# A change to a kernel

A Trainium2 kernel in raw Bass. Each change is traced through the code before it is run; then its result is given, and at the end why.

## The inputs

From the reference program:

~~~python
D_MODEL = 2048
BATCH = 1
SEQ = 256
DEPTH = 1
EPS = 1e-6
Q_BLOCK = 128
NEG = -1e30
MLA_HEADS = 8
MLA_Q_RANK = 512
MLA_KV_RANK = 256
MLA_NOPE = 128
MLA_ROPE = 64
MLA_V = 128
ROPE_THETA = 10000.0
NSA_HEADS = 16
NSA_KV_GROUPS = 2
NSA_HPG = NSA_HEADS // NSA_KV_GROUPS
NSA_DK = 64
NSA_DV = 64
CMP_LEN = 32
CMP_STRIDE = 16
CMP_HIDDEN = 256
SEL_LEN = 64
SEL_TOPK = 16
WINDOW = 512
FORCE_BONUS = 1e4
NSA_KV_WIDTH = NSA_KV_GROUPS * (NSA_DK + NSA_DV)
MIX_WIDTH = MLA_HEADS * MLA_V + NSA_HEADS * NSA_DV
MLP_HIDDEN = 4 * D_MODEL
IN_SIZES = (MLA_Q_RANK, MLA_KV_RANK, MLA_ROPE, NSA_HEADS * NSA_DK,
            NSA_KV_WIDTH, NSA_KV_WIDTH, NSA_KV_WIDTH, 3 * NSA_HEADS)
IN_WIDTH = sum(IN_SIZES)
kernel_name = "hybrid_mla_nsa_block"
_drawn_inputs = setup_inputs
def setup_inputs(seed: int = 0) -> dict:
    key = jax.random.key(seed)
    ks = jax.random.split(key, 24)
    f32 = jnp.float32
    def w(k, shape, fan_in):
        return jax.random.normal(k, shape, f32) * (fan_in ** -0.5)
    def gain(k, shape):
        return 1.0 + 0.02 * jax.random.normal(k, shape, f32)
    L = DEPTH
    return {
        "x": jax.random.normal(ks[0], (BATCH, SEQ, D_MODEL), f32),
        "positions": jnp.broadcast_to(jnp.arange(SEQ, dtype=jnp.int32), (BATCH, SEQ)),
        "attn_norm_w": gain(ks[1], (L, D_MODEL)),
        "w_in": w(ks[2], (L, D_MODEL, IN_WIDTH), D_MODEL),
        "mla_q_norm_w": gain(ks[3], (L, MLA_Q_RANK)),
        "mla_w_uq": w(ks[4], (L, MLA_Q_RANK, MLA_HEADS * (MLA_NOPE + MLA_ROPE)), MLA_Q_RANK),
        "mla_kv_norm_w": gain(ks[5], (L, MLA_KV_RANK)),
        "mla_w_ukv": w(ks[6], (L, MLA_KV_RANK, MLA_HEADS * (MLA_NOPE + MLA_V)), MLA_KV_RANK),
        "cmp_pos_k": 0.1 * jax.random.normal(ks[7], (L, CMP_LEN, NSA_DK), f32),
        "cmp_pos_v": 0.1 * jax.random.normal(ks[8], (L, CMP_LEN, NSA_DV), f32),
        "cmp_w1_k": w(ks[9], (L, CMP_LEN * NSA_DK, CMP_HIDDEN), CMP_LEN * NSA_DK),
        "cmp_w2_k": w(ks[10], (L, CMP_HIDDEN, NSA_DK), CMP_HIDDEN),
        "cmp_w1_v": w(ks[11], (L, CMP_LEN * NSA_DV, CMP_HIDDEN), CMP_LEN * NSA_DV),
        "cmp_w2_v": w(ks[12], (L, CMP_HIDDEN, NSA_DV), CMP_HIDDEN),
        "mla_out_norm_w": gain(ks[13], (L, MLA_HEADS * MLA_V)),
        "nsa_out_norm_w": gain(ks[14], (L, NSA_HEADS * NSA_DV)),
        "w_o": w(ks[15], (L, MIX_WIDTH, D_MODEL), MIX_WIDTH),
        "mlp_norm_w": gain(ks[16], (L, D_MODEL)),
        "w_up": w(ks[17], (L, D_MODEL, MLP_HIDDEN), D_MODEL),
        "w_down": w(ks[18], (L, MLP_HIDDEN, D_MODEL), MLP_HIDDEN),
        "final_norm_w": gain(ks[19], (D_MODEL,)),
    }
def setup_inputs(seed=0):
    import zlib
    import numpy as np
    out = dict(_drawn_inputs(seed))
    spreads = {}
    factors = {'mla_q_norm_w': 5.986,
     'mla_kv_norm_w': 3.747,
     'cmp_pos_k': 8.0,
     'mla_out_norm_w': 5.162,
     'nsa_out_norm_w': 5.519,
     'mlp_norm_w': 3.818,
     'final_norm_w': 2.929}
    for name, (base, spread) in spreads.items():
        noise = np.random.default_rng([zlib.crc32(name.encode()), seed]).standard_normal(out[name].shape)
        drawn = base * np.exp(spread * noise) if base else spread * noise
        out[name] = __import__('jax').numpy.asarray(drawn.astype(out[name].dtype))
    for name, factor in factors.items():
        out[name] = (out[name] * factor).astype(out[name].dtype)
    return out
~~~

## The kernel

This version passes the check below. Parts that the changes do not touch are left out, as marked.

~~~python
from contextlib import ExitStack
import numpy as np
import concourse.bass as bass
from concourse import mybir
F32 = mybir.dt.float32
F32R = mybir.dt.float32r
I32 = mybir.dt.int32
ALU = mybir.AluOpType
ACT = mybir.ActivationFunctionType
AX = mybir.AxisListType
P = 128
T, D = 256, 2048
TT = T // P
KT = D // P
EPS = 1e-6
QR, KVR, NOPE, ROPE, MH, MV = 512, 256, 128, 64, 8, 128
NH, NG, DK = 16, 2, 64
CMP_LEN, CMP_STRIDE, CMP_HID = 32, 16, 256
NC = (T - CMP_LEN) // CMP_STRIDE + 1
# ... lines 20 to 41 left out
CMP = (21, 23, 25, 27)
A_IN = (22, 24, 26, 28, 29, 30, 31, 32)
RAW, SPLIT = 4, 2
G = 8
# ... lines 46 to 96 left out
        split = [(part, (_c + 1, half)) for at, part, half in ORDER[_c == WO_N + 3] if at == _n]
# ... lines 98 to 109 left out
def build(nc, a, out):
    with ExitStack() as ctx:
        def seq(base, *specs):
            made = []
            for name, shape, dt in specs:
                made.append(nc.alloc_sbuf_tensor_at(name, shape, dt, offset=base))
                base += (4 * int(np.prod(shape[1:])) + 31) // 32 * 32
            return (*made, base)
# ... lines 118 to 120 left out
        w_hi, w_lo, raw, F_AT = seq(W_AT, ("w_hi", [P, SPLIT, 2048], F32R), ("w_lo", [P, SPLIT, 2048], F32R),
# ... lines 122 to 141 left out
        s_sum = s_both[:, :, :, 1, :]
# ... lines 143 to 156 left out
        ident, wcols, ones, r1, r1q, rc, rm, rn, ssq, root_w, A_AT = seq(
# ... lines 158 to 177 left out
        k2l, qpe, C_END = seq(L_AT, ("k2l", [P, 4, T], F32R), ("qpe", [P, TT, MH * ROPE], F32))
# ... lines 179 to 181 left out
        qpr, v_sb, Q_AT = seq(C_END, ("qpr", [P, TT, MH * ROPE], F32), ("v_sb", [P, TT, MH * MV], F32))
        assert Q2_END <= C_END + 4 * TT * MH * ROPE
        qh, knT, kpT, kpe, R_AT = seq(
            Q_AT, ("qh", [P, MH, T], F32R), ("knT", [P, MH, T], F32), ("kpT", [P, T], F32R), ("kpe", [P, TT, 2 * ROPE], F32))
        knL, e = seq(Q_AT + 4 * MH * T, ("knL", [P, MH, T], F32R))
# ... lines 187 to 192 left out
        assert e == R_AT
        di, prm0, _ = seq(L_AT, ("di", [P, SEEN], I32), ("prm0", [KT, P], F32))
        x_sb, _ = seq(C_END, ("x_sb", [P, TT, D], F32))
        h_sb, e = seq(Q_AT, ("h_sb", [P, TT, D], F32))
# ... lines 197 to 208 stand in the diff
        flat = ps[:, :, :].rearrange("p b n -> p (b n)")
        def bank(b, n=512, p0=0, p1=P):
            return ps[p0:p1, b, 0:n]
        def pairs(ap):
            return ap.rearrange("p (k t) -> p k t", k=2)
        def sems(*names):
            return [ctx.enter_context(nc.semaphore(n)) for n in names]
        x_in = sems("x_in0", "x_in1", "x_in2", "x_in3")
        x_first, = sems("x_first")
        raw_in = sems(*[f"raw_in{n}" for n in range(RAW)])
        prm0_in, prm_in, cst_in, w2_in, h_in, fw_in, stored = sems("prm0_in", "prm_in", "cst_in", "w2_in", "h_in", "fw_in", "stored")
        hi_done, half_hi, lo_done, w_used, w_half = sems("hi_done", "half_hi", "lo_done", "w_used", "w_half")
        first_done, head_in, head_hi, head_lo = sems("first_done", "head_in", "head_hi", "head_lo")
        next_in, = sems("next_in")
        act_free, dve_free = sems("act_free", "dve_free")
        pool_c, dve_c = sems("pool_c", "dve_c")
        consts, warm, tables, prm_t, wcols_ok = sems("consts", "warm", "tables", "prm_t", "wcols_ok")
        xt_t, xt_hi, xt_lo, ct_t, ct_hi, ct_lo = sems("xt_t", "xt_hi", "xt_lo", "ct_t", "ct_hi", "ct_lo")
        ssq_ok, rs_ok, ang_ok, sin_ok = sems("ssq_ok", "rs_ok", "ang_ok", "sin_ok")
        c_norm, kpe_ok, qpe_out, qpr_ok, qn_out, kn_out, v_out = sems(
            "c_norm", "kpe_ok", "qpe_out", "qpr_ok", "qn_out", "kn_out", "v_out")
        kv_t, kv_out, qp_t, qp_out, blk_f, blk_hi, blk_ok = sems(
            "kv_t", "kv_out", "qp_t", "qp_out", "blk_f", "blk_hi", "blk_ok")
        v_zero, v_pad, half_ok = sems("v_zero", "v_pad", "half_ok")
        vc_hi, vc_ok = sems("vc_hi", "vc_ok")
        half_lo, = sems("half_lo")
        g_low, g_sum, v_rest = sems("g_low", "g_sum", "v_rest")
        qn_lo, kh_ok, kn_lo, kp_lo, qs_hi, qs_lo = sems("qn_lo", "kh_ok", "kn_lo", "kp_lo", "qs_hi", "qs_lo")
        kd_ok, gexp, gate_ok, q_in, q_hi, q_lo, k_hi, rbc_ok, rr_t, rr_ok = sems(
            "kd_ok", "gexp", "gate_ok", "q_in", "q_hi", "q_lo", "k_hi", "rbc_ok", "rr_t", "rr_ok")
        g_sq, g_in, g_th, g_ok, g_t, g_turned, k_t, k_ok = sems(
            "g_sq", "g_in", "g_th", "g_ok", "g_t", "g_turned", "k_t", "k_ok")
        cs_t, cs_in, cs_sub, cs_exp, pc_ok, cb_ok = sems("cs_t", "cs_in", "cs_sub", "cs_exp", "pc_ok", "cb_ok")
        bias_ok, score_t, score_m, exp_ok, prob_ok, pt_t, pt_out, o_t = sems(
# ... lines 243 to 256 stand in the diff
        win = a["w_in"][0].rearrange("(k p) n -> p k n", p=P)
        uq = a["mla_w_uq"][0].rearrange("(k p) (h e) -> p k h e", p=P, e=NOPE + ROPE)
# ... lines 259 to 262 left out
        dn = a["w_down"][0].rearrange("(g k p) n -> p g k n", p=P, g=G)
# ... lines 264 to 290 left out
        def columns(c, half):
            n = int(np.prod(chunk(c)[1]))
            return (0, n) if half is None else (half * n // 2, (half + 1) * n // 2)
        LOOP0 = MLP0 + 8
        assert raw_slot(LOOP0) == 0 and split_slot(LOOP0) == 0
        def loads(c):
            return sum(len(chunk(k)[0]) for k in range(c % RAW, c + 1, RAW))
        def up_at(g, i):
            return 2 * (8 * g - 8 + i)
# ... lines 300 to 306 stand in the diff
            return 2 * (2 + 8 * (g - 1) + 2 * p + 2 if g else 1 + p // 2)
        def spent(n):
            return LOOP0 + n + 1
        x_rows = a["x"][0].rearrange("(t p) d -> t p d", p=P)
        o_rows = out[0].rearrange("(t p) d -> t p d", p=P)
# ... lines 312 to 318 left out
        def _(sp):
            sp.dma_start(prm0[:, :], a["attn_norm_w"][0].rearrange("(r p) -> r p", p=P)).then_inc(prm0_in, 16)
            def load_x(q):
                for t in range(TT):
                    part = slice(512 * q if q else 256, 512 * q + 512)
                    sp.dma_start(x_sb[:, t, part], x_rows[t][:, part]).then_inc(x_in[q], 16)
            for c in range(LOOP0):
# ... lines 326 to 328 left out
                dst = raw[:, raw_slot(c), 0:b * w].rearrange("p (b w) -> p b w", b=b)
# ... lines 330 to 334 left out
                else:
                    for k, piece in enumerate(src):
                        sp.dma_start(dst[:, k, :].rearrange("p (h e) -> p h e", h=piece.shape[1]), piece)\
                            .then_inc(raw_in[raw_slot(c)], 16)
                if c <= 3:
                    load_x(c)
                if c == RAW - 1:
                    for src, row, n in TABLE:
                        sp.dma_start(prm[row - KT:row - KT + n, :], src).then_inc(prm_in, 16)
                    sp.dma_start(posi[:, :], a["positions"].rearrange("b (t p) -> p (b t)", p=P),
                                  allow_slow_non_contiguous=True).then_inc(cst_in, 16)
                    sp.dma_start(invf[:, :], a["inv_freq"].rearrange("(o d) -> o d", o=1).broadcast_to((P, HALF))).then_inc(cst_in, 16)
                    for twice in range(2):
                        sp.dma_start(w2k[:, :, twice, :], a["cmp_w2_k"][0].rearrange("(k p) n -> p k n", p=P)).then_inc(w2_in, 16)
                    sp.dma_start(w2v[:, :, :], a["cmp_w2_v"][0].rearrange("(k p) n -> p k n", p=P)).then_inc(w2_in, 16)
                if c == WO_M + 4:
                    sp.wait_ge(y_lo, MH)
                    for t in range(TT):
                        sp.dma_start(h_sb[:, t, :], x_rows[t]).then_inc(h_in, 16)
            def place_free(n):
                if n < RAW:
# ... lines 356 to 361 stand in the diff
                sp.dma_start(dst, dn[:, g, k:k + 2, 1024 * half:1024 * half + 1024]).then_inc(raw_in[n % RAW], 16)
            for g in range(1, G):
                for i in range(8):
# ... lines 365 to 386 stand in the diff
                sp.dma_start(o_rows[1][:, part], h_sb[:, 1, part]).then_inc(stored, 16)
            sp.wait_ge(stored, 16 * 6)
        @block.gpsimd
        def _(pool):
            chain = [0]
            def link(ins):
                chain[0] += 1
                ins.then_inc(pool_c, 1)
                pool.wait_ge(pool_c, chain[0])
            link(pool.memset(ident[:, :], 0.0))
            link(pool.affine_select(out=ident[:, :], in_=ident[:, :], compare_op=ALU.not_equal, fill=1.0, base=0,
# ... lines 398 to 443 left out
            for i, off in enumerate((0, 128, 64, 192, 256, 384, 512, 640)):
                src = kv_sb[:, :, off:off + DK].unsqueeze(2).broadcast_to((P, TT, 2, DK))
# ... lines 446 to 467 left out
            for i in range(len(STEPS) + LAG + 1):
# ... lines 469 to 476 left out
                if i == NMLA:
                    pool.wait_ge(w_used, WO_M)
# ... lines 479 to 488 left out
                for u in range(15):
                    if LASTSTEP[u] + LAG + 1 == i:
# ... lines 491 to 496 stand in the diff
                pool.tensor_tensor(h_sb[:, t, 0:1024], h_sb[:, t, 0:1024], fw[:, 0:1024], ALU.mult).then_inc(weighted, 1)
        def queries(part):
            high = (q2a, q2b)[part // 2][:, :, 2 * (part % 2):2 * (part % 2) + 2, :]
            return high, qfa[:, :, :] if part < 2 else qfb[:, part % 2, :, :]
        def sums_ready(eng, t, group, last):
            if t == 0:
                eng.wait_ge(first_done, group + 1)
            else:
                eng.wait_ge(w_used, last + 1)
        @block.scalar
        def _(act):
# ... lines 508 to 510 left out
            act.activation(sink[:, 0:1], ones[:, :], ACT.Copy).then_inc(warm, 1)
# ... lines 512 to 559 left out
            for t in range(TT):
# ... lines 561 to 563 left out
                for i, (lo, hi) in enumerate(((0, QR), (QR, QR + KVR))):
                    act.wait_ge(ssq_ok, n)
                    n += 1
                    act.activation(sink[:, lo:hi], c_sb[:, t, lo:hi], ACT.Square,
                                   accum_out=ssq[:, 2 + 2 * i + t:3 + 2 * i + t]).then_inc(ssq_ok, 1)
# ... lines 569 to 589 left out
            for i, b0 in ((0, 2), (1, 4)):
# ... lines 591 to 594 left out
                if i:
                    for j in range(2):
                        act.wait_ge(kv_t, 1 + j)
                        src = pairs(bank(6 + j))
# ... lines 599 to 616 left out
            def slot(i):
# ... lines 618 to 634 left out
                for n in range(SOFT[i - 1], SOFT[i - 1] + both) if both else ():
# ... lines 636 to 638 left out
                    act.activation(p[:, P:SEEN], p[:, P:SEEN], ACT.Exp, scale=-1.0, bias=nmax[:, n, 1:2],
                                   accum_out=den[:, n, 1:2]).then_inc(exp_ok, 1)
# ... lines 641 to 645 left out
            for kind, i in PLAN:
# ... lines 647 to 685 left out
                elif kind == "c":
                    act.wait_ge(q_in, i + 1)
                    high, full = queries(i)
                    for e in range(2):
                        r = slice(64 * e, 64 * e + 64)
                        act.activation(high[r, e, :, :], full[r, :, :], ACT.Copy).then_inc(q_hi, 1)
            def turned_hi(k):
                act.wait_ge(ht_t, k + 1)
                act.activation(xT[:, 0, k, :], bank(4 + k % 4, T), ACT.Copy,
# ... lines 695 to 699 left out
            def weights_hi(n, g, i, c0, done):
                act.wait_ge(raw_in[n % RAW], landed(n))
                if n < RAW:
                    act.wait_ge(w_used, LOOP0 - 1 + n % 2)
                act.activation(high4[:, n % RAW, c0:2048], raw[:, n % RAW, c0:2048], ACT.Copy).then_inc(done, 1)
# ... lines 705 to 717 stand in the diff
                act.wait_ge(ready, count)
                act.activation(hid[:, blocks, :], hid[:, blocks, :], ACT.Relu).then_inc(hid_ok, 1)
                act.wait_ge(hid_ok, 2 * n - 1)
                act.activation(hid[:, blocks, :], hid[:, blocks, :], ACT.Square).then_inc(hid_ok, 1)
            def first_copy(half):
                act.wait_ge(w_used, MLP0 + 4 + 4 * half)
                b = 4 * half
                act.activation(hid[:, b:b + 4, :], ps[:, b:b + 4, 0:T], ACT.Copy).then_inc(up_half, 1)
            def up_copy(g, i):
                act.wait_ge(w_used, spent(up_at(g, i)))
# ... lines 728 to 733 stand in the diff
                act.activation(hidT[:, 2 * p:2 * p + 2, :, 0, :].rearrange("p k t n -> p (k t) n"),
                               hid[:, 2 * p:2 * p + 2, :].rearrange("p k (t n) -> p (k t) n", t=TT), ACT.Copy).then_inc(hd_hi, 1)
            def tile_sums_hi(g, p):
                act.wait_ge(s_ok, 3 * (4 * g + p + 1))
                act.activation(s_part[:, p, :, 0, :], s_sum[:, p, :, :], ACT.Copy).then_inc(s_hi, 1)
            for c in range(MLP0 + 1, LOOP0):
# ... lines 740 to 743 left out
                if c in (MLP0 + 3, MLP0 + 4):
                    t = c - MLP0 - 3
                    act.wait_ge(ssq_ok, 6 + t)
                    act.activation(sink2[:, :], h_sb[:, t, :], ACT.Square, accum_out=ssq[:, 10 + t:11 + t]).then_inc(ssq_ok, 1)
                if c == MLP0 + 5:
                    first_copy(0)
                if c == MLP0 + 6:
                    square_relu(slice(0, 4), 1, first_sum, 1)
# ... lines 752 to 756 left out
            sums_hi(1, 0)
            down_weights_hi(1, 0)
            first_copy(1)
            up_weights_hi(1, 1)
            square_relu(slice(4, 8), 2, first_sum, 2)
# ... lines 762 to 767 stand in the diff
                        up_weights_hi(g, i + 1)
                    elif g < G - 1:
# ... lines 770 to 785 left out
                    elif g < G - 1:
                        down_weights_hi(g + 1, 0)
# ... lines 788 to 801 stand in the diff
                down_weights_hi(G, j)
            for t in range(TT):
                act.wait_ge(added, t + 1)
                square_sum(t, 0, 1024, 12 + 2 * t, t)
            def square_root(t, last, before):
                act.wait_ge(fsq, before)
                act.wait_ge(rest_ok, t + 1)
                act.activation(rm[:, t:t + 1], ssq[:, last:last + 1], ACT.Sqrt, scale=1.0 / D, bias=ssq[:, 12 + 2 * t:13 + 2 * t])\
                    .then_inc(sqrt_ok, 1)
            act.wait_ge(last_in, 1)
            square_sum(0, 1024, D, 13, 2)
            square_root(0, 13, 3)
            act.wait_ge(root0, 1)
            act.wait_ge(weighted, 1)
            act.activation(h_sb[:, 0, 0:1024], h_sb[:, 0, 0:1024], ACT.Copy, scale=rc[:, 0:1]).then_inc(normed0, 1)
# ... lines 817 to 831 left out
        def _(dve):
            chain = [0]
            def link(ins):
                chain[0] += 1
                ins.then_inc(dve_c, 1)
                dve.wait_ge(dve_c, chain[0])
# ... lines 838 to 938 left out
            for y in range(2):
                for g in range(NG):
                    for half in range(2):
                        src = kcT[:, 2 * y + g, 16 * half:16 * half + 16 * NC].rearrange("p (n k two) -> p k n two", n=NC, two=2)[:, :, :, 0]
# ... lines 943 to 1027 left out
            def mean_square(part, dst):
                dve.wait_ge(ysum_t, part + 1)
                square = ssq[:, 6 + 2 * part:8 + 2 * part]
                sums = ps[:, 7, 256:258] if part else ps[:, 5, 0:TT]
# ... lines 1032 to 1142 left out
            def up_weights_lo(g, i):
                n = up_at(g, i)
                dve.wait_ge(up_hi, 8 * (g - 1) + i + 1)
# ... lines 1146 to 1170 stand in the diff
                dve.wait_ge(hid_ok, hidden_blocks(g, p))
            def hidden_lo(g, p):
                dve.wait_ge(hd_hi, 4 * g + p + 1)
                high, rest = [hidT[:, 2 * p:2 * p + 2, :, part, :].rearrange("p k t n -> p (k t) n") for part in range(2)]
                low(rest, hid[:, 2 * p:2 * p + 2, :].rearrange("p k (t n) -> p (k t) n", t=TT), high).then_inc(hd_lo, 1)
            def hidden_parts(g, p):
                q = 3 * (4 * g + p)
                hidden_ready(g, p)
# ... lines 1179 to 1194 stand in the diff
            def first_add(half):
                dve.wait_ge(up_half, half + 1)
                b, o = 4 * half, hid[:, 4 * half:4 * half + 4, :]
                dve.tensor_tensor(o, ps[:, b:b + 4, T:2 * T], o, ALU.add).then_inc(first_sum, 1)
# ... lines 1199 to 1219 stand in the diff
                    for k in range(4 * (c - MLP0) + 4, 4 * (c - MLP0) + 8):
                        turned_lo(k)
                if c == MLP0 + 5:
# ... lines 1223 to 1227 left out
            link(dve.tensor_scalar(r1q[:, :], ssq[:, 10:12], 1.0 / D, EPS, ALU.mult, ALU.add))
            link(dve.reciprocal(r1[:, :], r1q[:, :]))
            weight_sums(1, 0)
# ... lines 1231 to 1233 left out
            weight_sums_lo(1, 0)
            first_add(1)
            down_weights_lo(1, 0)
# ... lines 1237 to 1244 stand in the diff
                        up_weights_lo(g, i + 1)
                    elif g < G - 1:
                        up_weights_lo(g + 1, 0)
                    else:
# ... lines 1249 to 1271 stand in the diff
                    if i >= 5 and g < G - 1:
                        tile_sums_lo(g, i - 5)
            def last_down():
                for t in range(TT):
                    sums_ready(dve, t, 7, LOOP0 + down_at(G, 3))
# ... lines 1277 to 1303 stand in the diff
            def last_add(t, c0, c1):
                o = h_sb[:, t, c0:c1]
                b0 = 2048 + 1024 * t - 1024
                dve.scalar_tensor_tensor(out=o, in0=flat[:, b0 + c0:b0 + c1], scalar=r1[:, t:t + 1], in1=o,
                                         op0=ALU.mult, op1=ALU.add).then_inc(last_in, 1)
            def root(t, part, rest, before, done):
                y, w, minus, half = rc[:, t:t + 1], rc[:, 2 + t:3 + t], root_w[:, t:t + 1], root_w[:, 2 + t:3 + t]
                link(dve.tensor_scalar(half, rest, -0.5, None, ALU.mult))
                dve.wait_ge(fsq, before)
                link(dve.scalar_tensor_tensor(out=minus, in0=part, scalar=-0.5 / D, in1=half, op0=ALU.mult, op1=ALU.add))
# ... lines 1314 to 1316 left out
                dve.scalar_tensor_tensor(out=y, in0=w, scalar=1.5, in1=y, op0=ALU.add, op1=ALU.mult).then_inc(done, 1)
            def last_norm(t, c0, c1):
                o = h_sb[:, t, c0:c1]
                dve.scalar_tensor_tensor(out=o, in0=o, scalar=rc[:, t:t + 1], in1=fw[:, c0:c1],
                                         op0=ALU.mult, op1=ALU.mult).then_inc(normed1, 1)
            dve.wait_ge(first_done, 9)
# ... lines 1323 to 1329 stand in the diff
            root(0, ssq[:, 13:14], ssq[:, 12:13], 3, root0)
            dve.wait_ge(last_t, 1)
# ... lines 1332 to 1338 stand in the diff
            dve.wait_ge(last_t, 3)
            dve.wait_ge(last_in, 3)
            o = h_sb[:, 1, 1792:D]
            dve.scalar_tensor_tensor(out=o, in0=bank(0, 256), scalar=r1[:, 1:2], in1=o, op0=ALU.mult, op1=ALU.add).then_inc(last_in, 1)
            dve.wait_ge(fsq, 4)
            link(dve.scalar_tensor_tensor(out=ssq[:, 14:15], in0=ssq[:, 15:16], scalar=1.0 / D, in1=ssq[:, 14:15],
                                          op0=ALU.mult, op1=ALU.add))
            dve.wait_ge(fsq, 5)
            dve.scalar_tensor_tensor(out=ssq[:, 14:15], in0=ssq[:, 10:11], scalar=1.0 / D, in1=ssq[:, 14:15],
# ... lines 1348 to 1354 left out
        def _(pe):
            def products(slot, shape, stationary, base, start, stop, free=None, only=None, freed=False, by_tile=False, second=None):
                blocks, width = shape
                cols = [(n, min(width, n + 512)) for n in range(0, width, 512)]
                for outer in range(TT if by_tile else blocks):
                    for inner in range(blocks if by_tile else TT):
# ... lines 1361 to 1367 left out
                        first, last = start and b == 0, stop and b == blocks - 1
# ... lines 1369 to 1578 left out
            def slot(i):
# ... lines 1580 to 1596 left out
                if 0 <= j < len(STEPS):
# ... lines 1598 to 1608 left out
                    else:
                        o = bank(7, T)
                        if kind == "mla":
                            first, last = True, True
                            v = [v_sb[:, t, MV * h:MV * h + MV] for t in range(TT)]
                        else:
# ... lines 1615 to 1618 left out
                            first, last = branch == 0 and e == 0, False
# ... lines 1620 to 1623 left out
            def q_products(c, only):
                part, half, s = A_IN.index(c) // 2, A_IN.index(c) % 2, split_slot(c)
# ... lines 1626 to 1643 left out
            for kind, i in PLAN:
# ... lines 1645 to 1652 left out
                elif kind == "w":
                    if i == CMP[0]:
                        pe.wait_ge(blk_ok, 1)
                    y, half, s = CMP.index(i) // 2, CMP.index(i) % 2, split_slot(i)
# ... lines 1657 to 1765 left out
            def up_block(g, i):
                n, q = up_at(g, i), 8 * (g - 1) + i
                s = n % RAW
# ... lines 1769 to 1775 left out
                              start=k == 0, stop=False)
                pe.wait_ge(up_lo, q + 1)
# ... lines 1778 to 1785 stand in the diff
                def tile_sum(part, j):
                    return s_part[:, p, j - 1, part, :]
                def block(part, at):
                    return (high4, low4)[part][:, w, 512 * at:512 * at + 512]
# ... lines 1790 to 1831 stand in the diff
                                c0 = base + 1024 * t + 512 * c
                                v = slice(1024 * b + 512 * c, 1024 * b + 512 * c + 512)
                                pe.matmul(flat[:, c0:c0 + 512], of_hidden(part, 2 * p + b, t), high4[:, w, v],
                                          start=start and b == 0 and part == 0, stop=False)
                    pe.wait_ge(dn_lo, 8 * (g - 1) + i + 1)
                    for b in range(2):
                        for c in range(2):
                            c0 = base + 1024 * t + 512 * c
# ... lines 1840 to 1861 stand in the diff
                    k = 2 * (j - 4) + b
                    o = bank(0, width) if apart else flat[:, HIGH[t] + n0:HIGH[t] + n0 + width]
                    w = slice(1024 * b + n0, 1024 * b + n0 + width)
# ... lines 1865 to 1868 left out
            for j in (6, 7):
                pe.wait_ge(dn_lo, 8 * (G - 1) + j + 1)
                for n0 in (0, 512):
                    m = last_block(0, j, n0)
            m.then_inc(first_done, 1)
            pe.wait_ge(added, 2)
# ... lines 1875 to 1895 left out
~~~

## The check

Each version is built for the chip and then run in the instruction-level simulator with its race detector on. The run must end, and the outputs must be finite and agree with the reference within bounds. A version can fail by a data race, a semaphore race, a deadlock, NaN or inf, wrong values, a read of memory that it has not written, or a refusal by the build. The simulator fills memory that was never written with NaN and refuses most reads of bytes that still belong to an earlier tile.

## Change 1, to the kernel above

~~~diff
--- before.py
+++ after.py
@@ -197,12 +197,16 @@
         assert e <= R_AT
         sink2, e = seq(C_END, ("sink2", [P, D], F32))
         assert e <= Q_AT
-        hid, acc, T_AT = seq(A_AT, ("hid", [P, 8, T], F32), ("acc", [P, TT, 1024], F32))
+        T_AT = A_AT + 3 * P
         t_low, t_high, e = seq(T_AT, ("t_low", [P, 2, 2048], F32R), ("t_high", [P, 2, 2048], F32R))
+        t_sum, e = seq(T_AT, ("t_sum", [P, 2, 2048], F32))
+        sink3, e = seq(T_AT, ("sink3", [P, 1024], F32))
+        whole, e = seq(T_AT, ("whole", [P, 2, 7, 512], F32))
+        hid, acc, e = seq(T_AT + 4 * 4 * 2048, ("hid", [P, 8, T], F32), ("acc", [P, 1024], F32))
         assert e <= Q_AT
-        t_sum, e = seq(T_AT, ("t_sum", [P, 2, 2048], F32))
-        acc7, e = seq(Q_AT + 4 * TT * D, ("acc7", [P, 7, 512], F32))
+        stage, e = seq(Q_AT + 4 * TT * D, ("stage", [P, 7, 512], F32))
         assert e <= nc.sbuf_usable_end
+        sums = nc.dram_tensor("product_sums", (P, 2, 7, 512), F32, kind="Internal").ap()
         fw, e = seq(X_AT, ("fw", [P, D], F32))
         assert e <= Y_AT
         ps = ctx.enter_context(nc.psum_tensor("ps", [P, 8, 512], F32))
@@ -243,14 +247,14 @@
             "bias_ok", "score_t", "score_m", "exp_ok", "prob_ok", "pt_t", "pt_out", "o_t")
         y_out, y_sq, y_hi, y_lo, sq_sum, ysum_t, ysum_ok, yr_ok, guessed = sems(
             "y_out", "y_sq", "y_hi", "y_lo", "sq_sum", "ysum_t", "ysum_ok", "yr_ok", "guessed")
-        merged, added, weighted, normed0, normed1, fsq, root_ok = sems(
-            "merged", "added", "weighted", "normed0", "normed1", "fsq", "root_ok")
+        merged, added, weighted, normed0, normed1, fsq = sems(
+            "merged", "added", "weighted", "normed0", "normed1", "fsq")
         ht_t, ht_hi, ht_lo, hd_hi, hd_lo = sems("ht_t", "ht_hi", "ht_lo", "hd_hi", "hd_lo")
         up_hi, up_lo, dn_hi, dn_lo, sum_ok, sum_hi, sum_lo = sems(
             "up_hi", "up_lo", "dn_hi", "dn_lo", "sum_ok", "sum_hi", "sum_lo")
         first_sum, up_half, up_sum, hid_ok, s_ok, s_hi, s_lo = sems(
             "first_sum", "up_half", "up_sum", "hid_ok", "s_ok", "s_hi", "s_lo")
-        prod_out, half_t, half_out = sems("prod_out", "half_t", "half_out")
+        prod_out, stage_in, back0, back1 = sems("prod_out", "stage_in", "back0", "back1")
         last_t, last_in, weighted0, root0, root1 = sems("last_t", "last_in", "weighted0", "root0", "root1")
         sin_table, = sems("sin_table")
         rest_ok, sqrt_ok, sqrt_table, root_n = sems("rest_ok", "sqrt_ok", "sqrt_table", "root_n")
@@ -300,7 +304,7 @@
         def down_at(g, i):
             return up_at(g, i) + 1 if g < G else up_at(G, 0) + i
         def quad(n):
-            return n % 2 == 1 and n < up_at(G, 0) and n // 2 % 8 < 4
+            return n % 2 == 1 and n < up_at(G, 0)
         def landed(n):
             return 16 * (loads(LOOP0 - RAW + n % RAW) + sum(2 if quad(m) else 1 for m in range(n % RAW, n + 1, RAW)))
         def hidden_blocks(g, p):
@@ -356,6 +360,13 @@
                     sp.wait_ge(lo_done, LOOP0 + n - RAW + 1)
                 else:
                     sp.wait_ge(w_used, spent(n - RAW))
+            def load_quad(g, i):
+                n, half, k = down_at(g, i), i // 4, 2 * (i % 4)
+                place_free(n)
+                dst = raw[:, n % RAW, :].rearrange("p (b n) -> p b n", b=4)
+                for c, into in enumerate((dst[:, 1:3, :], dst[:, 0:4:3, :])):
+                    c0 = 1024 * half + 512 * c
+                    sp.dma_start(into, dn[:, g - 1, k:k + 2, c0:c0 + 512]).then_inc(raw_in[n % RAW], 16)
             def load_down(n, g, k, half):
                 place_free(n)
                 dst = raw[:, n % RAW, :].rearrange("p (a n) -> p a n", a=2)
@@ -365,22 +376,20 @@
                     n = up_at(g, i)
                     place_free(n)
                     sp.dma_start(raw[:, n % RAW, :].rearrange("p (k n) -> p k n", k=KT), upb[:, :, g, i, :]).then_inc(raw_in[n % RAW], 16)
-                    n = down_at(g, i)
-                    if i < 4:
-                        place_free(n)
-                        dst = raw[:, n % RAW, :].rearrange("p (b n) -> p b n", b=4)
-                        for half, into in enumerate((dst[:, 1:3, :], dst[:, 0:4:3, :])):
-                            sp.dma_start(into, dn[:, g - 1, 2 * i:2 * i + 2, 512 * half:512 * half + 512]).then_inc(raw_in[n % RAW], 16)
-                    else:
-                        load_down(n, g - 1, 2 * (i - 4), 1)
+                    load_quad(g, i)
             for j in range(8):
+                if j == 4:
+                    for half, back in enumerate((back0, back1)):
+                        sp.wait_ge(stage_in, 16 * (2 * G - 3 + half))
+                        sp.wait_ge(w_used, spent(down_at(G - 1, 7)))
+                        sp.dma_start(whole[:, half, :, :], sums[:, half, :, :]).then_inc(back, 16)
                 load_down(down_at(G, j), G - 1, 2 * (j % 4), j // 4)
             sp.wait_ge(w_used, spent(up_at(G - 1, 7)))
             sp.dma_start(fw[:, :], a["final_norm_w"].rearrange("(o d) -> o d", o=1).broadcast_to((P, D))).then_inc(fw_in, 16)
             sp.wait_ge(normed0, 1)
             sp.dma_start(o_rows[0][:, 0:1024], h_sb[:, 0, 0:1024]).then_inc(stored, 16)
             sp.wait_ge(normed1, 1)
-            sp.dma_start(o_rows[0][:, 1024:D], acc[:, 0, :]).then_inc(stored, 16)
+            sp.dma_start(o_rows[0][:, 1024:D], acc[:, :]).then_inc(stored, 16)
             for q, (done, count) in enumerate(((normed1, 2), (normed0, 2), (normed1, 3))):
                 sp.wait_ge(done, count)
                 part = (slice(1024, 1280), slice(0, 512), slice(1280, D))[q]
@@ -491,6 +500,19 @@
                         sum_squares(u)
                 if i == LASTSTEP[MH] + LAG + 2:
                     root_of_sums(0, rm[:, :])
+            def add_products(g, half):
+                pool.wait_ge(prod_out, 7 * (2 * (g - 1) + half + 1))
+                if g == 1:
+                    pool.dma_start(sums[:, half, :, :], stage[:, :, :]).then_inc(stage_in, 16)
+                else:
+                    pool.dma_start(sums[:, half, :, :], stage[:, :, :], accum_op=ALU.add).then_inc(stage_in, 16)
+            for g in range(1, G):
+                for i in range(8):
+                    if i == 0 and g > 1:
+                        add_products(g - 1, 1)
+                    if i == 4:
+                        add_products(g, 0)
+            add_products(G - 1, 1)
             pool.wait_ge(fw_in, 16)
             for t in range(TT):
                 pool.wait_ge(fsq, t + 1)
@@ -705,13 +727,13 @@
             def up_weights_hi(g, i):
                 weights_hi(up_at(g, i), g, i, 0, up_hi)
             def down_weights_hi(g, i):
-                weights_hi(down_at(g, i), g, i, 512 if g < G and i < 4 else 0, dn_hi)
-            def sums_hi(g, p):
-                s = 4 * (g - 1) + p
+                weights_hi(down_at(g, i), g, i, 512 if g < G else 0, dn_hi)
+            def sums_hi(g, i):
+                s = 8 * (g - 1) + i
                 for half in range(2):
                     act.wait_ge(sum_ok, 3 * s + (3 if half else 1))
                     if half == 0 and s >= 2:
-                        act.wait_ge(w_used, spent(down_at((s - 2) // 4 + 1, (s - 2) % 4)))
+                        act.wait_ge(w_used, spent(2 * s - 3))
                     c = slice(1024 * half, 1024 * half + 1024)
                     act.activation(t_high[:, s % 2, c], t_sum[:, s % 2, c], ACT.Copy).then_inc(sum_hi, 1)
             def square_relu(blocks, n, ready, count):
@@ -728,6 +750,13 @@
                 act.wait_ge(hd_lo, 4 * (g - 1) + i // 2 + 1)
                 act.wait_ge(s_ok, 3 * (4 * (g - 1) + i // 2 + 1))
                 act.activation(hid[:, i, :], bank(0, T), ACT.Copy).then_inc(up_half, 1)
+            def products_out(g, half):
+                m = 2 * (g - 1) + half
+                act.wait_ge(w_used, spent(down_at(g, 4 * half + 3)))
+                if m:
+                    act.wait_ge(stage_in, 16 * m)
+                for b in range(1, 8):
+                    act.activation(stage[:, b - 1, :], bank(b), ACT.Copy).then_inc(prod_out, 1)
             def hidden_hi(g, p):
                 act.wait_ge(hid_ok, hidden_blocks(g, p))
                 act.wait_ge(w_used, spent(down_at(g, 4 + p)) if g else MLP0)
@@ -762,6 +791,10 @@
             hidden_hi(0, 2)
             for g in range(1, G):
                 for i in range(8):
+                    if i == 0 and g > 1:
+                        products_out(g - 1, 1)
+                    if i == 4:
+                        products_out(g, 0)
                     if (g, i) == (1, 0):
                         up_copy(1, 0)
                     elif i < 7:
@@ -788,14 +821,15 @@
                     else:
                         down_weights_hi(G, 1)
                     square_relu(slice(i, i + 1), 3 + 8 * (g - 1) + i, up_sum, 8 * (g - 1) + i + 1)
-                    if i < 3:
+                    if i < 7:
                         sums_hi(g, i + 1)
-                    elif i == 7 and g < G - 1:
+                    elif g < G - 1:
                         sums_hi(g + 1, 0)
             def square_sum(t, c0, c1, into, n):
                 if n:
                     act.wait_ge(fsq, n)
-                act.activation(sink2[:, 0:c1 - c0], h_sb[:, t, c0:c1], ACT.Square, accum_out=ssq[:, into:into + 1]).then_inc(fsq, 1)
+                act.activation(sink3[:, 0:c1 - c0], h_sb[:, t, c0:c1], ACT.Square, accum_out=ssq[:, into:into + 1]).then_inc(fsq, 1)
+            products_out(G - 1, 1)
             down_weights_hi(G, 2)
             hidden_hi(G - 1, 3)
             for j in range(3, 8):
@@ -1146,25 +1180,25 @@
                 low(low4[:, n % RAW, :], raw[:, n % RAW, :], high4[:, n % RAW, :]).then_inc(up_lo, 1)
             def down_weights_lo(g, i):
                 n = down_at(g, i)
-                c0 = 512 if g < G and i < 4 else 0
+                c0 = 512 if g < G else 0
                 if c0:
-                    dve.wait_ge(sum_ok, 3 * (4 * (g - 1) + i + 1))
+                    dve.wait_ge(sum_ok, 3 * (8 * (g - 1) + i + 1))
                 dve.wait_ge(dn_hi, 8 * (g - 1) + i + 1)
                 low(low4[:, n % RAW, c0:2048], raw[:, n % RAW, c0:2048], high4[:, n % RAW, c0:2048]).then_inc(dn_lo, 1)
-            def weight_sums(g, p):
-                n, s = down_at(g, p), 4 * (g - 1) + p
+            def weight_sums(g, i):
+                n, s = down_at(g, i), 8 * (g - 1) + i
                 dve.wait_ge(raw_in[n % RAW], landed(n))
                 if s >= 2:
-                    dve.wait_ge(w_used, spent(down_at((s - 2) // 4 + 1, (s - 2) % 4)))
+                    dve.wait_ge(w_used, spent(2 * s - 3))
                 r = raw[:, n % RAW, :].rearrange("p (b n) -> p b n", b=4)
                 o = t_sum[:, s % 2, :].rearrange("p (b n) -> p b n", b=4)
-                dve.tensor_tensor(o[:, 0:2, :], r[:, 0:1, :].broadcast_to((P, 2, 512)), r[:, 1:4:2, :], ALU.subtract).then_inc(sum_ok, 1)
+                dve.tensor_tensor(o[:, 0:2, :], r[:, 0:1, :].broadcast_to((P, 2, 512)), r[:, 1:4:2, :], ALU.add).then_inc(sum_ok, 1)
                 dve.wait_ge(sum_ok, 3 * s + 1)
-                dve.tensor_tensor(o[:, 2, :], r[:, 3, :], o[:, 0, :], ALU.subtract).then_inc(sum_ok, 1)
+                dve.tensor_tensor(o[:, 2, :], o[:, 0, :], r[:, 3, :], ALU.add).then_inc(sum_ok, 1)
                 dve.wait_ge(sum_ok, 3 * s + 2)
-                dve.tensor_tensor(o[:, 3, :], o[:, 2, :], r[:, 2, :], ALU.subtract).then_inc(sum_ok, 1)
-            def weight_sums_lo(g, p):
-                s = 4 * (g - 1) + p
+                dve.tensor_tensor(o[:, 3, :], o[:, 2, :], r[:, 2, :], ALU.add).then_inc(sum_ok, 1)
+            def weight_sums_lo(g, i):
+                s = 8 * (g - 1) + i
                 dve.wait_ge(sum_hi, 2 * s + 2)
                 low(t_low[:, s % 2, :], t_sum[:, s % 2, :], t_high[:, s % 2, :]).then_inc(sum_lo, 1)
             def hidden_ready(g, p):
@@ -1179,16 +1213,16 @@
                 if g < G - 1:
                     dve.wait_ge(w_used, spent(down_at(g, 4 + p)) if g else MLP0)
                     a11, a12 = [hid[:, 2 * p + j, 0:P] for j in range(2)]
-                    a21, a22 = [hid[:, 2 * p + j, P:T] for j in range(2)]
-                    s1, s2, s3, s4 = [s_sum[:, p, j, :] for j in range(4)]
-                    dve.tensor_tensor(s3, a21, a11, ALU.subtract).then_inc(s_ok, 1)
-                    dve.tensor_tensor(s1, a21, a22, ALU.add)
+                    near = hid[:, 2 * p:2 * p + 2, :].rearrange("p k (t n) -> p (k t) n", t=TT)[:, 0:4:3, :]
+                    s3, s1, s2, s4 = [s_sum[:, p, j, :] for j in range(4)]
+                    dve.tensor_tensor(s_sum[:, p, 0:2, :], hid[:, 2 * p:2 * p + 1, P:T].broadcast_to((P, 2, P)), near, ALU.subtract)\
+                        .then_inc(s_ok, 1)
                     dve.wait_ge(s_ok, q + 1)
-                    dve.tensor_tensor(s2, s3, a22, ALU.add).then_inc(s_ok, 1)
+                    dve.tensor_tensor(s2, s1, a11, ALU.subtract).then_inc(s_ok, 1)
                 hidden_lo(g, p)
                 if g < G - 1:
                     dve.wait_ge(s_ok, q + 2)
-                    dve.tensor_tensor(s4, a12, s2, ALU.subtract).then_inc(s_ok, 1)
+                    dve.tensor_tensor(s4, a12, s2, ALU.add).then_inc(s_ok, 1)
             def tile_sums_lo(g, p):
                 dve.wait_ge(s_hi, 4 * g + p + 1)
                 low(s_part[:, p, :, 1, :], s_sum[:, p, :, :], s_part[:, p, :, 0, :]).then_inc(s_lo, 1)
@@ -1199,21 +1233,6 @@
             def up_add(g, i):
                 dve.wait_ge(up_half, 2 + 8 * (g - 1) + i + 1)
                 dve.tensor_tensor(hid[:, i, :], ps[:, 0, T:2 * T], hid[:, i, :], ALU.add).then_inc(up_sum, 1)
-            def products_out(g, banks):
-                dve.wait_ge(w_used, spent(down_at(g, 3)))
-                for b in banks:
-                    o = acc7[:, b - 1, :]
-                    m = dve.tensor_copy(o, bank(b)) if g == 1 else dve.tensor_tensor(o, bank(b), o, ALU.add)
-                    m.then_inc(prod_out, 1)
-            def half_add(g):
-                for t in range(TT):
-                    if t == 0:
-                        dve.wait_ge(half_t, g)
-                    else:
-                        dve.wait_ge(w_used, spent(down_at(g, 7)))
-                    o, src = acc[:, t, :], flat[:, 2048 + 1024 * t:3072 + 1024 * t]
-                    m = dve.tensor_copy(o, src) if g == 1 else dve.tensor_tensor(o, src, o, ALU.add)
-                    m.then_inc(half_out, 1)
             for c in range(MLP0 + 1, LOOP0):
                 split_lo(c)
                 if c <= MLP0 + 2:
@@ -1237,8 +1256,6 @@
             hidden_parts(0, 2)
             for g in range(1, G):
                 for i in range(8):
-                    if i == 4:
-                        products_out(g, (4, 5, 6, 7))
                     if i == 1:
                         hidden_parts(g - 1, 3)
                     if i < 7:
@@ -1249,23 +1266,18 @@
                         down_weights_lo(G, 0)
                     if i == 1:
                         tile_sums_lo(g - 1, 3)
-                    if i == 4:
-                        products_out(g, (1, 2, 3))
                     if i >= 5:
                         hidden_parts(g, i - 5)
                     up_add(g, i)
                     if i == 0 and g == 1:
                         tile_sums_lo(0, 2)
-                    if i < 3:
+                    if i < 7:
+                        down_weights_lo(g, i + 1)
                         weight_sums(g, i + 1)
-                        down_weights_lo(g, i + 1)
                         weight_sums_lo(g, i + 1)
-                    elif i < 7:
-                        down_weights_lo(g, i + 1)
                     elif g < G - 1:
+                        down_weights_lo(g + 1, 0)
                         weight_sums(g + 1, 0)
-                        half_add(g)
-                        down_weights_lo(g + 1, 0)
                         weight_sums_lo(g + 1, 0)
                     else:
                         down_weights_lo(G, 1)
@@ -1277,27 +1289,27 @@
                     o = h_sb[:, t, 0:1024]
                     dve.scalar_tensor_tensor(out=o, in0=flat[:, 1024 * t:1024 * t + 1024], scalar=r1[:, t:t + 1], in1=o,
                                              op0=ALU.mult, op1=ALU.add).then_inc(added, 1)
-            def combine(dst, x, y, op):
-                link(dve.tensor_tensor(acc7[:, dst, :], acc7[:, x, :], acc7[:, y, :], op))
-            def merge(t, c0, c1, src):
-                o = h_sb[:, t, c0:c1]
-                dve.scalar_tensor_tensor(out=o, in0=src, scalar=r1[:, t:t + 1], in1=o, op0=ALU.mult, op1=ALU.add).then_inc(merged, 1)
-            half_add(G - 1)
+            def combine(half, dst, x, y, op):
+                w = whole[:, half, :, :]
+                link(dve.tensor_tensor(w[:, dst, :], w[:, x, :], w[:, y, :], op))
+            def merge(half):
+                dve.wait_ge((back0, back1)[half], 16)
+                for dst, x, y, op in ((1, 0, 1, ALU.add), (0, 0, 5, ALU.add), (6, 6, 0, ALU.subtract), (0, 4, 0, ALU.subtract),
+                                      (2, 0, 2, ALU.add), (3, 3, 6, ALU.subtract), (6, 6, 4, ALU.add)):
+                    combine(half, dst, x, y, op)
+                for n, q in enumerate((1, 2, 3, 6)):
+                    t, c0 = n // 2, 1024 * half + 512 * (n % 2)
+                    o = h_sb[:, t, c0:c0 + 512]
+                    dve.scalar_tensor_tensor(out=o, in0=whole[:, half, q, :], scalar=r1[:, t:t + 1], in1=o, op0=ALU.mult, op1=ALU.add)\
+                        .then_inc(merged, 1)
             hidden_parts(G - 1, 3)
-            down_weights_lo(G, 2)
-            for n, (dst, x, y, op) in enumerate(((1, 0, 1, ALU.add), (0, 0, 5, ALU.add), (6, 0, 6, ALU.add), (0, 0, 4, ALU.add),
-                                                 (2, 0, 2, ALU.add), (3, 6, 3, ALU.subtract), (6, 6, 4, ALU.add))):
-                combine(dst, x, y, op)
-                if n == 3:
-                    down_weights_lo(G, 3)
-            for n, q in enumerate((1, 2, 3, 6)):
-                merge(n // 2, 512 * (n % 2), 512 * (n % 2) + 512, acc7[:, q, :])
-            dve.wait_ge(half_out, 2 * (G - 1))
-            for t in range(TT):
-                merge(t, 1024, D, acc[:, t, :])
-            for j in range(4, 6):
+            for j in range(2, 4):
                 down_weights_lo(G, j)
-            dve.wait_ge(merged, 6)
+            merge(0)
+            down_weights_lo(G, 4)
+            merge(1)
+            down_weights_lo(G, 5)
+            dve.wait_ge(merged, 8)
             last_down()
             for j in range(6, 8):
                 down_weights_lo(G, j)
@@ -1323,7 +1335,7 @@
             last_add(0, 1024, D)
             dve.wait_ge(fw_in, 16)
             dve.wait_ge(last_in, 1)
-            dve.tensor_tensor(acc[:, 0, :], h_sb[:, 0, 1024:D], fw[:, 1024:D], ALU.mult).then_inc(weighted0, 1)
+            dve.tensor_tensor(acc[:, :], h_sb[:, 0, 1024:D], fw[:, 1024:D], ALU.mult).then_inc(weighted0, 1)
             dve.wait_ge(fsq, 2)
             dve.tensor_scalar(ssq[:, 12:13], ssq[:, 12:13], 1.0 / D, EPS, ALU.mult, ALU.add).then_inc(rest_ok, 1)
             dve.wait_ge(rest_ok, 1)
@@ -1332,7 +1344,7 @@
             last_add(1, 1024, 1536)
             dve.wait_ge(root0, 1)
             dve.wait_ge(weighted0, 1)
-            dve.tensor_scalar(acc[:, 0, :], acc[:, 0, :], rc[:, 0:1], None, ALU.mult).then_inc(normed1, 1)
+            dve.tensor_scalar(acc[:, :], acc[:, :], rc[:, 0:1], None, ALU.mult).then_inc(normed1, 1)
             link(dve.tensor_scalar(ssq[:, 14:15], ssq[:, 14:15], 1.0 / D, EPS, ALU.mult, ALU.add))
             dve.wait_ge(last_t, 2)
             last_add(1, 1536, D)
@@ -1778,8 +1790,9 @@
                 for k in range(KT):
                     m = pe.matmul(bank(0, T), low4[:, s, P * k:P * k + P], xT[:, 0, k, :], start=False, stop=k == KT - 1)
                 m.then_inc(w_used, 1)
-            def down_quad(g, p):
-                n, s = down_at(g, p), 4 * (g - 1) + p
+            def down_quad(g, i):
+                n, s, p = down_at(g, i), 8 * (g - 1) + i, i % 4
+                m = 2 * (g - 1) + i // 4
                 w = n % RAW
                 def tile(part, j, t):
                     return hidT[:, 2 * p + j, t, part, :]
@@ -1790,42 +1803,40 @@
                 def block_sum(part, at):
                     return (t_high, t_low)[part][:, s % 2, 512 * at:512 * at + 512]
                 left = {1: lambda part: tile(part, 0, 0), 2: lambda part: tile(part, 1, 0), 3: lambda part: tile_sum(part, 4),
-                        4: lambda part: tile(part, 1, 1), 5: lambda part: tile_sum(part, 1), 6: lambda part: tile_sum(part, 2),
-                        7: lambda part: tile_sum(part, 3)}
+                        4: lambda part: tile(part, 1, 1), 5: lambda part: tile_sum(part, 2), 6: lambda part: tile_sum(part, 3),
+                        7: lambda part: tile_sum(part, 1)}
                 right = {1: lambda part: block(part, 1), 2: lambda part: block(part, 2), 3: lambda part: block(part, 3),
                          4: lambda part: block_sum(part, 3), 5: lambda part: block_sum(part, 0),
                          6: lambda part: block_sum(part, 2), 7: lambda part: block_sum(part, 1)}
                 pe.wait_ge(hd_lo, 4 * (g - 1) + p + 1)
                 pe.wait_ge(s_lo, 4 * (g - 1) + p + 1)
-                pe.wait_ge(dn_hi, 8 * (g - 1) + p + 1)
+                pe.wait_ge(dn_hi, s + 1)
                 for b in (1, 2, 3, 5, 7, 6, 4):
-                    if b == 1 and p == 0 and g > 1:
-                        pe.wait_ge(prod_out, 7 * (g - 1))
+                    if b == 1 and p == 0 and m:
+                        pe.wait_ge(prod_out, 7 * m)
                     if b == 5:
                         pe.wait_ge(sum_hi, 2 * s + 2)
-                        if p == 0 and g == 1:
+                        if s == 0:
                             pe.wait_ge(first_sum, 2)
-                        elif p == 0:
-                            pe.wait_ge(half_out, 2 * (g - 1))
                     pe.matmul(bank(b), left[b](0), right[b](0), start=p == 0, stop=False)
                     pe.matmul(bank(b), left[b](1), right[b](0), start=False, stop=False)
                 for b in (1, 2, 3, 5, 7, 6, 4):
                     if b == 1:
-                        pe.wait_ge(dn_lo, 8 * (g - 1) + p + 1)
+                        pe.wait_ge(dn_lo, s + 1)
                     if b == 5:
                         pe.wait_ge(sum_lo, s + 1)
-                    m = pe.matmul(bank(b), left[b](0), right[b](1), start=False, stop=p == 3)
-                m.then_inc(w_used, 1)
-            def down_half(g, i, base, start, stop, done):
-                n, p = down_at(g, i), i % 4
+                    last = pe.matmul(bank(b), left[b](0), right[b](1), start=False, stop=p == 3)
+                last.then_inc(w_used, 1)
+            def down_half(i, base, start, stop):
+                g, n, p = G, down_at(G, i), i % 4
                 w = n % RAW
                 pe.wait_ge(hd_lo, 4 * (g - 1) + p + 1)
                 pe.wait_ge(dn_hi, 8 * (g - 1) + i + 1)
                 for t in range(TT):
-                    if start and g < G:
-                        pe.wait_ge(prod_out, 7 * (g - 1) + 2 + 2 * t)
-                    if start and g == G and i == 4:
-                        pe.wait_ge(half_out, 2 * (G - 2) + t + 1)
+                    if start and i == 0:
+                        pe.wait_ge(prod_out, 7 * (2 * G - 3) + 1 + 2 * t)
+                    if start and i == 4:
+                        pe.wait_ge(prod_out, 7 * (2 * G - 2))
                     for part in range(2):
                         for b in range(2):
                             for c in range(2):
@@ -1840,22 +1851,18 @@
                             v = slice(1024 * b + 512 * c, 1024 * b + 512 * c + 512)
                             m = pe.matmul(flat[:, c0:c0 + 512], of_hidden(0, 2 * p + b, t), low4[:, w, v], start=False, stop=stop and b == 1)
                     if stop and t == 0:
-                        m.then_inc(done, 1)
+                        m.then_inc(first_done, 1)
                 m.then_inc(w_used, 1)
             for g in range(1, G):
                 for i in range(8):
                     up_block(g, i)
-                    if i < 4:
-                        down_quad(g, i)
-                    else:
-                        down_half(g, i, 2048, i == 4, i == 7, half_t)
+                    down_quad(g, i)
             for j in range(4):
                 if j == 0:
                     pe.wait_ge(up_sum, 8 * (G - 1))
-                    pe.wait_ge(prod_out, 7 * (G - 1))
-                down_half(G, j, 0, j == 0, j == 3, first_done)
+                down_half(j, 0, j == 0, j == 3)
             for j in range(4, 6):
-                down_half(G, j, 2048, j == 4, False, first_done)
+                down_half(j, 2048, j == 4, False)
             def last_block(t, j, n0, width=512, apart=False):
                 s = down_at(G, j) % RAW
                 for b in range(2):
~~~

### Trace

1. Diff in order.
- Layout: `hid`, `acc` move behind `t_low`/`t_high`; `acc` becomes [P,1024]; `whole` and `sink3` alias the `t_*` bytes; `acc7` becomes `stage`; a DRAM tensor `sums` is added.
- Semaphores: `half_t`, `half_out`, `root_ok` go; `stage_in`, `back0`, `back1` come.
- `quad(n)` now covers all odd n below `up_at(G, 0)`, so all eight down chunks of a group are quads.
- SP: `load_quad` for all i; at j == 4 it loads `whole` from `sums`.
- Pool: `add_products` writes or accumulates `stage` into `sums`.
- ACT: `sums_hi` counts 8 per group; `products_out` copies banks 1 to 7; `square_sum` writes `sink3`.
- DVE: `weight_sums`, `down_weights_lo` and `hidden_parts` change signs and counts; `products_out` and `half_add` go; the call order in the loop changes; `merge` is rewritten.
- PE: `down_quad` for i 0 to 7; `down_half` only for g = G.

2. Space. Earlier, `hid` (8192 bytes per partition), `acc` (8192) and the two `t_*` buffers (32768) summed to 49152 from `A_AT`. Now 384 + 32768 + 8192 + 4096 = 45440, below the old end, under the same `assert e <= Q_AT`. `whole` is 2·7·512·4 = 28672, inside the 32768 of `t_low`/`t_high`. What sits in the 384 bytes at `A_AT` is in lines left out.

3. Do the DRAM accumulates overlap each other? The Trainium skill's DMA page warns that an accumulate reads its destination and writes later, and must wait for the earlier DMA's semaphore. Pool waits `prod_out >= 7(m+1)`; ACT raises those only after `act.wait_ge(stage_in, 16 * m)`. For m = 2, that is 32, so DMAs 0 and 1 have both landed. Only one DMA on `stage_in` is in flight at a time, so partial counts cannot mix. The g = 1 DMAs write plainly, so `sums` is initialised before it is added to. Accumulate issued from gpsimd is the legal path.

4. The read back: SP waits `stage_in` 16·13 = 208 for half 0 (m = 12 is the thirteenth DMA) and 224 for half 1. `whole` overlays `t_*`, and `spent(down_at(7, 7))` covers PE's last read of those. That closes the aliasing with the PE operands.

5. PSUM banks 1 to 7. PE at p == 0 waits `prod_out` 7·m, for example 7 at (1, 4) and 14 at (2, 0); ACT copies after `spent(down_at(g, 4*half+3))`. For G, `down_half(0)` waits 91+1 for t = 0 (banks 0, 1) and 91+3 for t = 1 (banks 2, 3), then 98 before banks 4 to 7. Bank 0 is released by `up_sum` 56. The banks match the copy order 1 to 7.

6. Slot reuse in `t_sum`/`t_high`. s − 2 has chunk n = 2(s−2)+1 = 2s − 3; s = 2 gives n = 1 = `down_at(1, 0)`, s = 8 gives 13 = `down_at(1, 6)`. The bound is right on ACT and DVE.

7. The moved calls on DVE. The old order for i < 3 was `weight_sums(g, i + 1)`, `down_weights_lo(g, i + 1)`, `weight_sums_lo(g, i + 1)`. The new order is `down_weights_lo(g, i + 1)`, `weight_sums(g, i + 1)`, `weight_sums_lo(g, i + 1)`. Question: does `down_weights_lo` wait on anything that `weight_sums` raises? It holds `if c0: dve.wait_ge(sum_ok, 3 * (8 * (g - 1) + i + 1))`, and `c0` is 512 for every g < G, all i.

8. Counting `sum_ok`. `weight_sums(g, i)` with s = 8(g−1)+i raises it three times, from 3s to 3s+3 = 3(8(g−1)+i+1). The wait in `down_weights_lo(g, i)` is therefore exactly the value that `weight_sums(g, i)` leaves behind, so the sums must be issued first.
- Prelude: `weight_sums(1, 0)` is issued, `sum_ok` reaches 3; `down_weights_lo(1, 0)` waits 3 and passes.
- Loop g = 1, i = 0: `down_weights_lo(1, 1)` waits 3·(0+1+1) = 6. Issued so far is only `weight_sums(1, 0)`, giving 3. `weight_sums(1, 1)`, the only source of increments 4 to 6, stands after the wait in the same DVE program.

9. Could another engine supply them? The printed increments of `sum_ok` are all three in `weight_sums`, all on `dve`. ACT only waits on it in `sums_hi`; PE waits on `sum_hi`. The lines left out between the prelude calls could not sensibly issue `weight_sums(1, 1)` early, since the loop at i = 0 issues it, and a second one would shift every count of 3 per s. A wait on the DVE blocks what follows on that in-order stream, so DVE stops at 3 < 6 for ever.

10. What follows. ACT's `sums_hi(1, 1)` waits `sum_ok` 3·1+1 = 4 and also stops; PE's `down_quad(1, 1)` lacks `dn_lo` 2 and `sum_hi` 4. No engine can raise `sum_ok`. The same cycle stands for every i < 7, and at i == 7 for `down_weights_lo(g + 1, 0)` before `weight_sums(g + 1, 0)`, which waits 3·(8g+1) with 24g reached.

11. Remaining places. In `hidden_parts` the s-sums are now s3 = a21−a11, s1 = a21−a22, s2 = s1−a11 and s4 = a12+s2. `s1` lies in the same instruction as `s3`, before the `s_ok` q+1 wait, so the read of `s1` is ordered. `near` takes rows 0 and 3 of (k t), that is a11 and a22, which agrees. `merge` takes links on each combine, and `merged` counts 4 per half, total 8, matching `dve.wait_ge(merged, 8)`.

12. Weighing. The DRAM traffic, banks and slot counts close on printed lines. The self-wait on `sum_ok` at g = 1, i = 0 occurs on every schedule, before any product sums are read back, and nothing printed can release it. The forecast is that the run never ends: a deadlock on the vector engine.

Verdict before the run: it deadlocks (chance of passing: 3 in 100).

### Result

The version was refused by the build.

~~~text
AssertionError: dma_start(accum_op=add): each DMA descriptor would accumulate 3584 source elements, over the DGE compute engine's limit of 2048 (NEURON_ISA_TPB_DMA_MAX_CCE_ELEMENT); on TRN2 such a descriptor aborts, hangs or returns wrong sums. Pass max_dma_last_dim=8192 (bytes) or smaller to split the rows.
  line 1900, in kernel: build(nc, args, out)
  line 398, in build: @block.gpsimd
  line 514, in _: add_products(g, 0)
  line 508, in add_products: pool.dma_start(sums[:, half, :, :], stage[:, :, :], accum_op=ALU.add).then_inc(stage_in, 16)
~~~

## Trying a fix

The build refuses the accumulating `dma_start` in `add_products(g, 0)`. Each partition row of `stage[:, :, :]` is 7 · 512 = 3584 contiguous float32 elements, and so is its row of `sums`; the message's limit is 2048 per descriptor. The change's `accum_op=ALU.add` line set this off. A repair must split the row but keep one DMA, since `stage_in` counts 16 per call. A cap of 7168 bytes, under the message's 8192, cuts the 14336-byte row into two equal pieces of 1792 elements. The plain write for `g == 1` does not accumulate. Behind this stands the deadlock of steps 7 to 10: `down_weights_lo` waits for `sum_ok` from a later `weight_sums` on the same engine. Both loop branches need `weight_sums` first; dropping the wait would leave its raw reads unordered before `dn_lo`.

~~~diff
--- before.py
+++ after.py
@@ -506,5 +506,5 @@
                     pool.dma_start(sums[:, half, :, :], stage[:, :, :]).then_inc(stage_in, 16)
                 else:
-                    pool.dma_start(sums[:, half, :, :], stage[:, :, :], accum_op=ALU.add).then_inc(stage_in, 16)
+                    pool.dma_start(sums[:, half, :, :], stage[:, :, :], accum_op=ALU.add, max_dma_last_dim=7168).then_inc(stage_in, 16)
             for g in range(1, G):
                 for i in range(8):
@@ -1273,10 +1273,10 @@
                         tile_sums_lo(0, 2)
                     if i < 7:
+                        weight_sums(g, i + 1)
                         down_weights_lo(g, i + 1)
-                        weight_sums(g, i + 1)
                         weight_sums_lo(g, i + 1)
                     elif g < G - 1:
+                        weight_sums(g + 1, 0)
                         down_weights_lo(g + 1, 0)
-                        weight_sums(g + 1, 0)
                         weight_sums_lo(g + 1, 0)
                     else:
~~~

Two pieces of 1792 elements stay under 2048, and the completion increment stays 16. With `weight_sums` first, `sum_ok` reaches 6 before `down_weights_lo(1, 1)` waits for 6, and 24g + 3 at each group end with g < G - 1. The signs of the seven products, the bank waits and `merged` 8 agree on recount. The risks left are the moved `hid` over regions whose earlier uses are left out, and how the option splits the rows. A pass is likelier than not. Chance of passing: 77 in 100.

The patched version failed with a data race.

~~~text
RaceCondition: Single-core race (core 0)
WRITE(hid_147) without proper synchronization with prior op WRITE(sink2_141) which is Activation instruction #352, but this WRITE is only synchronized with Activation instructions through #350.
Prior Instruction I-1715 : ACT Activation wait:S[ssq_ok]>=7 out=[dt.float32@sink2_141_set:[[2048, 128], [1, 2048]], dt.float32@ssq_87_set+11:[[16, 128], [1, 1]]] in=[dt.float32@h_sb_140_set+2048:[[4096, 128], [1, 2048]], 0, 1, 0] func=ActivationFunctionType.Square  update:S[ssq_ok]++1
Current Instruction I-1720 : ACT Activation wait:S[w_used]>=53 out=[dt.float32@hid_147_set:[[2048, 128], [1, 1024]]] in=[dt.float32@ps_set:[[4096, 128], [512, 4], [1, 256]], 0, 1, 0] func=ActivationFunctionType.Copy  update:S[up_half]++1
~~~

### A second try, on top of the first

The first try's two faults no longer show: the build accepts the DMA, and the simulator now reports a race that the build's refusal hid. The message says the ACT write of `hid_147` is unordered after the ACT write of `sink2_141`. Change 1 moved `hid` from `A_AT` to `T_AT + 4 * 4 * 2048`, 33152 bytes past `A_AT`, where it meets `sink2` at `C_END`. The Square for `t == 1` waits `ssq_ok` 7 and raises it to 8; `first_copy(0)` waits only `w_used` 53, and ACT's own waits reach only the Square of `t == 0`. Queue order does not supply the missing completion. `first_copy` must wait `ssq_ok` 8 before it writes `hid`. Moving `hid` back would put it on the `t_*` bytes; a wait keeps the layout.

~~~diff
--- before.py
+++ after.py
@@ -744,4 +744,5 @@
             def first_copy(half):
                 act.wait_ge(w_used, MLP0 + 4 + 4 * half)
+                act.wait_ge(ssq_ok, 8)
                 b = 4 * half
                 act.activation(hid[:, b:b + 4, :], ps[:, b:b + 4, 0:T], ACT.Copy).then_inc(up_half, 1)
~~~

Both Squares are issued before `first_copy(0)`, at `MLP0 + 3` and `MLP0 + 4`, so the wait for 8 can always be met and orders the two writes; `first_copy(1)` then passes at once. No count or byte moves. The risk is another overlap behind this one: `t_sum`, `acc` or `stage` against earlier buffers, or the accumulates in DRAM. The waits printed for those close, so a pass is likely. Chance of passing: 77 in 100.

The patched version passed the check.

The patched version passed in the simulator, though it was not run on a chip. The patch cures the fault. "A repair must split the row but keep one DMA" is false: several DMAs with recounted `stage_in` waits would do. Two pieces of 1792 elements are inferred. No run tested the reordering alone.

## Why change 1 failed

The rule that decides the build's refusal is a size bound: one DMA descriptor may accumulate at most 2048 elements. The message prints it, and the Trainium skill's DMA page gives the same maximum for the collective-compute unit on trn2. Before the change the running sums were added by `dve.tensor_tensor` in SBUF, so no DMA accumulated. The g == 1 branch is a plain copy, so the first accumulating call that the build meets is `add_products(2, 0)`.

The race shown by the first try follows another rule: when two SBUF buffers share bytes, the later write needs a wait or an explicit drain that covers the earlier one, on the same engine too. While `hid` began at `A_AT`, the kernel passed the check without a wait in `first_copy` for the second Square.

On a chip. The build refuses this version, so no program exists and nothing reaches a chip.

The trace in hindsight. Step 3 reached the guilty line and closed it with "Accumulate issued from gpsimd is the legal path." It checked which engine may accumulate and the ordering between rounds, and assumed that the size was legal.

Step 2 compared the end of the new layout with the old end and stopped there. It did not ask which earlier buffers the moved `hid` now covers, and the race with `sink2` lay there. `C_END` rests on lines left out, but a trace could have named the overlap as open.

The deadlock of steps 7 to 10 recounts correctly. No run showed it, because the build stopped first and both tries already had `weight_sums` ahead of `down_weights_lo`. Step 12 erred in saying that the DRAM traffic closes on printed lines, since the size of the accumulate was never counted, and in forecasting a run that never ends, since the build refuses the version before any run.

To carry over. When a change adds a DMA with `accum_op`, multiply out the contiguous elements per row and compare them with 2048, besides checking the issuing engine and the waits. When it moves a buffer, look for a wait on the last use of whatever held its new bytes.
